# A change to a kernel

A Trainium2 kernel in raw Bass. Each change is traced through the code before it is run; then its result is given, and at the end why.

## The inputs

From the reference program:

~~~python
D_MODEL = 1024
BATCH = 1
SEQ = 2048
DEPTH = 1
CHUNK = 64
N_META = 16
PREFIX_LEN = 128
HEAD_DIM = 64
A_HEADS = 8
A_KV_HEADS = 2
A_GROUP = A_HEADS // A_KV_HEADS
WINDOW = 128
WINDOW_CHUNKS = WINDOW // CHUNK
B_HEADS = 8
Q_BLOCK = 128
D_MIX = (A_HEADS + B_HEADS) * HEAD_DIM
N_BUCKETS = 32
MAX_DISTANCE = 128
N_GROUPS = 4
EXPERTS_PER_GROUP = 8
N_EXPERTS = N_GROUPS * EXPERTS_PER_GROUP
TOP_K_IN_GROUP = 2
D_EXPERT = 512
MOE_BLOCK = 128
LN_EPS = 1e-5
DN_ALPHA = (2 * DEPTH) ** 0.25
DN_BETA = (8 * DEPTH) ** -0.25
N_IN = 2 * A_HEADS * 0 + A_HEADS * HEAD_DIM + 2 * A_KV_HEADS * HEAD_DIM + 3 * B_HEADS * HEAD_DIM + B_HEADS
kernel_name = "hybrid_swa_sink_fox_hmoe_block"
_drawn_inputs = setup_inputs
def setup_inputs(seed: int = 0) -> dict:
    key = jax.random.key(seed)
    ks = jax.random.split(key, 24)
    f32 = jnp.float32
    def nrm(k, shape, scale):
        return jax.random.normal(k, shape, f32) * scale
    return {
        'x': nrm(ks[0], (BATCH, SEQ, D_MODEL), 1.0),
        'meta': nrm(ks[1], (N_META, D_MODEL), 1.0),
        'ln_in_g': 1.0 + nrm(ks[2], (D_MODEL,), 0.02),
        'ln_in_b': nrm(ks[3], (D_MODEL,), 0.02),
        'rel_bias': nrm(ks[4], (N_BUCKETS, A_HEADS), 0.5),
        'w_in': nrm(ks[5], (DEPTH, D_MODEL, N_IN), D_MODEL ** -0.5),
        'b_f': jnp.linspace(1.0, 6.0, B_HEADS, dtype=f32)[None, :] + nrm(ks[6], (DEPTH, B_HEADS), 0.1),
        'sinks': nrm(ks[7], (DEPTH, A_HEADS), 0.5),
        'w_o': nrm(ks[8], (DEPTH, D_MIX, D_MODEL), D_MIX ** -0.5 * DN_BETA),
        'ln1_g': 1.0 + nrm(ks[9], (DEPTH, D_MODEL), 0.02),
        'ln1_b': nrm(ks[10], (DEPTH, D_MODEL), 0.02),
        'w_rg': nrm(ks[11], (DEPTH, D_MODEL, N_GROUPS), D_MODEL ** -0.5),
        'b_rg': nrm(ks[12], (DEPTH, N_GROUPS), 0.01),
        'w_re': nrm(ks[13], (DEPTH, D_MODEL, N_EXPERTS), D_MODEL ** -0.5),
        'b_re': nrm(ks[14], (DEPTH, N_EXPERTS), 0.01),
        'w_e_gate': nrm(ks[15], (DEPTH, N_EXPERTS, D_MODEL, D_EXPERT), D_MODEL ** -0.5),
        'w_e_up': nrm(ks[16], (DEPTH, N_EXPERTS, D_MODEL, D_EXPERT), D_MODEL ** -0.5),
        'w_e_down': nrm(ks[17], (DEPTH, N_EXPERTS, D_EXPERT, D_MODEL), D_EXPERT ** -0.5 * DN_BETA),
        'ln2_g': 1.0 + nrm(ks[18], (DEPTH, D_MODEL), 0.02),
        'ln2_b': nrm(ks[19], (DEPTH, D_MODEL), 0.02),
    }
def setup_inputs(seed=0):
    import zlib
    import numpy as np
    out = dict(_drawn_inputs(seed))
    spreads = {}
    factors = {'meta': 8.022,
     'sinks': 64.0,
     'b_rg': 7.108,
     'b_re': 19.711,
     'ln2_g': 8.469,
     'ln2_b': 8.271}
    for name, (base, spread) in spreads.items():
        noise = np.random.default_rng([zlib.crc32(name.encode()), seed]).standard_normal(out[name].shape)
        drawn = base * np.exp(spread * noise) if base else spread * noise
        out[name] = __import__('jax').numpy.asarray(drawn.astype(out[name].dtype))
    for name, factor in factors.items():
        out[name] = (out[name] * factor).astype(out[name].dtype)
    return out
~~~

## The kernel

This version passes the check below. Parts that the changes do not touch are left out, as marked.

~~~python
from contextlib import ExitStack
import concourse.bass as bass
from concourse import mybir
ALU = mybir.AluOpType
ACT = mybir.ActivationFunctionType
AX = mybir.AxisListType
F32 = mybir.dt.float32
F32R = mybir.dt.float32r
I32 = mybir.dt.int32
U32 = mybir.dt.uint32
P = 128
D = 1024
KT = D // P
SEQ = 2048
META = 16
TOK = SEQ + META
TILES = SEQ // P
HD = 64
A_HEADS = 8
A_KV = 2
# ... lines 21 to 32 left out
D_EXPERT = 512
# ... lines 34 to 43 left out
def wait(engine, sem, value):
    if isinstance(value, int) and value <= 0:
        return
    engine.wait_ge(sem, value)
class Space:
    def __init__(self, nc, ctx, phase, sems):
        self.nc, self.ctx, self.phase, self.sems = nc, ctx, phase, sems
        self.cleared = []
        ctx.callback(self.clear)
    def sb(self, name, shape, dt=F32):
        return self.ctx.enter_context(self.nc.sbuf_tensor(f"{self.phase}_{name}", shape, dt))
    def ps(self, name, shape, dt=F32):
        return self.ctx.enter_context(self.nc.psum_tensor(f"{self.phase}_{name}", shape, dt))
    def sem(self, name):
        self.cleared.append(self.nc.alloc_semaphore(name=f"{self.phase}_{name}"))
        return self.cleared[-1]
# ... lines 60 to 67 left out
def phase_project(nc, sems, ident, t, gates):
    with ExitStack() as ctx:
# ... lines 70 to 84 left out
        GW = GROUP_CHUNKS * P
        w_raw = m.sb("w_raw", [P, 2, KT, GW])
        w_hi = m.sb("w_hi", [P, 2, KT, GW], F32R)
        w_lo = m.sb("w_lo", [P, 2, KT, GW], F32R)
# ... lines 89 to 227 left out
        def _(act):
            def weights_high(sb, g):
# ... lines 230 to 235 left out
                nc.scalar.activation(w_hi[:, g % 2], w_raw[:, g % 2], ACT.Copy).then_inc(w_high, 1)
# ... lines 237 to 303 left out
        def _(dve):
            def weights_low(sb, g):
                G = GROUPS * sb + g
                dve.wait_ge(w_high, G + 1)
                nc.vector.tensor_tensor(w_lo[:, g % 2], w_raw[:, g % 2], w_hi[:, g % 2].bitcast(F32),
                                        ALU.subtract).then_inc(w_split, 1)
            def norm(tile, rows):
# ... lines 311 to 315 left out
                nc.vector.scalar_tensor_tensor(out=hrow[0:rows, slot], in0=xt[0:rows, slot],
                                               scalar=nmean[0:rows, slot:slot + 1], in1=gain[0:rows],
                                               op0=ALU.add, op1=ALU.mult).then_inc(normed, 1)
                dve.wait_ge(scaled, n + 1)
                dve.wait_ge(normed, n + 1)
                nc.vector.scalar_tensor_tensor(out=hrow[0:rows, slot], in0=hrow[0:rows, slot],
                                               scalar=rstd[0:rows, slot:slot + 1], in1=shift[0:rows],
                                               op0=ALU.mult, op1=ALU.add).then_inc(h_ready, 1)
            def turn_low(tile, out, high, src):
                dve.wait_ge(hT_high, tile[0] + 1)
                nc.vector.tensor_tensor(out, src, high.bitcast(F32), ALU.subtract).then_inc(hT_split, 1)
# ... lines 327 to 334 left out
            for j in range(4):
# ... lines 336 to 338 left out
                if j == 0:
                    weights_low(0, 0)
                    dve.wait_ge(wf_high, 1)
                    nc.vector.tensor_tensor(wf_lo[:, :, 0:B_HEADS], wf_raw[:], wf_hi[:, :, 0:B_HEADS].bitcast(F32),
                                            ALU.subtract).then_inc(wf_split, 1)
# ... lines 344 to 368 left out
        def _(pe):
# ... lines 370 to 387 left out
            def body(sb, first, last):
# ... lines 389 to 391 left out
                def turn_v(vi, c):
                    pe.wait_ge(chunk_out, CPS * sb + c + 1)
                    wait(pe, v_ready, 5 * sb + vi)
                    for j in range(4):
                        done = nc.tensor.transpose(ps_v[:, j * P:(j + 1) * P], vT[:, vi % 2, j * P:(j + 1) * P], ident[:])
                    done.then_inc(v_turned, 1)
                pe.wait_ge(hT_split, 1 + 4 * (sb + 1))
                for c in range(CPS):
# ... lines 400 to 408 left out
                    if first and (c in meta_chunks or c == CHUNKS):
                        i = meta_chunks.index(c) if c != CHUNKS else 10
                        done = products(ps_meta[:, i * META:(i + 1) * META], whi, wlo, mT_hi[:], mT_lo[:])
                        if c == CHUNKS:
                            done.then_inc(meta_done, 1)
# ... lines 414 to 419 left out
                if first:
# ... lines 421 to 425 left out
                    for i in range(4):
                        done = nc.tensor.transpose(ps_v[0:META, i * P:(i + 1) * P],
                                                   meta_out[:, meta_chunks.index(V_CHUNKS[i + 1])], ident[:])
                    done.then_inc(meta_turned, 1)
# ... lines 430 to 432 left out
    half = N_BUCKETS // 2
# ... lines 434 to 447 left out
def phase_window(nc, sems, ident, t, gates):
    with ExitStack() as ctx:
        m = Space(nc, ctx, "win", sems)
        PREV = META + CHUNK
        SPAN = PREV + P
# ... lines 453 to 466 left out
        tick = m.sb("tick", [1, 8])
# ... lines 468 to 649 left out
        def _(dve):
# ... lines 651 to 660 left out
            nc.vector.tensor_scalar(forget[:], forget[:], b_forget[:], None, ALU.add).then_inc(dstep, 1)
            dve.wait_ge(dstep, 1)
            nc.vector.tensor_scalar(fm[:], forget[:], 0.0, None, ALU.min).then_inc(dstep, 1)
            for kv in range(A_KV):
                dve.wait_ge(k_high, 2 * (kv + 1))
                for (src, dst), (_, high) in zip(windows(kv, k_lo), windows(kv, k_hi)):
                    nc.vector.tensor_tensor(dst, src, high.bitcast(F32), ALU.subtract).then_inc(k_split, 1)
            def queries_low(n, slot, use):
                dve.wait_ge(q_high, n + 1)
                nc.vector.tensor_tensor(q_two[HD:P, slot], q_raw[HD:P, slot], q_two[HD:P, slot].bitcast(F32),
                                        ALU.subtract).then_inc(q_split, 1)
            def add_bias(n, slot, use, half):
                add = bias0 if is_tile(n, 0) else bias
# ... lines 674 to 687 left out
                if half == 1:
                    wait(dve, sink_exp, n - 1)
                    nc.vector.tensor_tensor(gap[:, slot], sink[:], top[:, slot], ALU.subtract).then_inc(gapped, 1)
# ... lines 691 to 694 left out
            def sums(n, slot, use):
                dve.wait_ge(probs, A_HEADS * (n + 1))
                dve.wait_ge(sink_exp, n + 1)
                nc.vector.tensor_tensor(inv[:, slot], total[:, slot], esink[:, slot], ALU.add).then_inc(summed, 1)
# ... lines 699 to 713 left out
            nc.vector.tensor_tensor(forget[:], fa[:], fm[:], ALU.subtract).then_inc(dstep, 1)
            dve.wait_ge(dstep, 3)
            nc.vector.tensor_tensor_scan(fa[:], one[:].to_broadcast([B_HEADS, TOK]), forget[:], 0.0,
                                         ALU.mult, ALU.add).then_inc(dstep, 1)
# ... lines 718 to 739 left out
        def _(pe):
# ... lines 741 to 744 left out
            def scores(n, slot, use):
                pe.wait_ge(q_split, n + 1)
                for h in range(A_HEADS):
# ... lines 748 to 752 left out
                    done = nc.tensor.matmul(out, q_two[:, slot, h], window_of(k_lo, kv, n), start=False, stop=True)
                    if h % 2:
                        done.then_inc(s_done, 1)
            def turn(n, slot, use, i):
# ... lines 757 to 760 left out
                for j, h in enumerate(heads):
                    out = ps_pT[:, i % 2, j * P:(j + 1) * P]
                    if i % 2 == 0:
                        done = nc.tensor.transpose(out[0:PREV], s[:, slot, h, 0:PREV], ident[:])
                    else:
                        done = nc.tensor.transpose(out, s[:, slot, h, PREV:SPAN], ident[:])
                done.then_inc(p_turned, 1)
            def values(n, slot, use, kv):
# ... lines 769 to 773 left out
                cols = slice(kv * HD, (kv + 1) * HD)
# ... lines 775 to 777 left out
            def turn_back(n, slot, use):
                for kv in range(A_KV):
                    pe.wait_ge(oT_out, 2 * n + kv + 1)
                    for j in range(4):
                        done = nc.tensor.transpose(ps_o[kv][:, j * P:(j + 1) * P], oT[:, kv, j * P:(j + 1) * P], ident[:])
                    done.then_inc(o_turned, 1)
# ... lines 784 to 817 left out
def phase_forget(nc, sems, ident, t):
    with ExitStack() as ctx:
# ... lines 820 to 824 left out
        S_BANKS, T_BANKS = 3, 3
        P_SLOTS = 4
        SLOTS = 4
# ... lines 828 to 847 left out
        tick = m.sb("tick", [1, 8 * SLOTS])
# ... lines 849 to 912 left out
        def _(sp):
            def body(pair, last):
                for u in range(2):
                    head = 2 * pair + u
                    row = u * HD + pair * P
                    cols = bass.ds(A_KV * HD + row, HD)
# ... lines 919 to 929 left out
                    sp.dma_start(v_raw[:, 0:TILES], t["v"][0:SEQ, cols].rearrange("(b p) d -> p b d", p=P)
                                 ).then_inc(v_in, 16)
                    sp.dma_start(v_raw[0:META, TILES], t["v"][SEQ:TOK, cols]).then_inc(v_in, 16)
# ... lines 933 to 937 left out
        def _(pool):
# ... lines 939 to 943 left out
            def split_low(pair, u):
                head = 2 * pair + u
                pool.wait_ge(k_high, head + 1)
                nc.gpsimd.tensor_tensor(k_lo[:, u], k_raw[:], k_hi[:, u].bitcast(F32), ALU.subtract).then_inc(k_split, 1)
                pool.wait_ge(k_split, head + 1)
                pool.wait_ge(q_high, head + 1)
                nc.gpsimd.tensor_tensor(q_two[HD:P, u], q_raw[HD:P], q_two[HD:P, u].bitcast(F32),
                                        ALU.subtract).then_inc(q_split, 1)
                pool.wait_ge(q_split, head + 1)
                pool.wait_ge(v_high, head + 1)
                nc.gpsimd.tensor_tensor(v_lo[:, u], v_raw[:], v_hi[:, u].bitcast(F32), ALU.subtract).then_inc(v_split, 1)
# ... lines 955 to 969 left out
        def _(act):
# ... lines 971 to 980 left out
            def exponentials(pair, n, piece, first, width):
# ... lines 982 to 985 left out
                done = nc.scalar.activation(s[:, slot, first:first + width], s[:, slot, first:first + width], ACT.Exp,
                                            bias=ntop[:, slot:slot + 1], accum_out=total[:, n % (2 * SLOTS), piece:piece + 1])
                done.then_inc(probs, 1)
            def probabilities_high(pair, number, blocks):
                act.wait_ge(p_turned, GRS * pair + number + 1)
                wait(act, pv_group, GRS * pair + number + 1 - P_SLOTS)
                cols = slice(0, len(blocks) * P)
                nc.scalar.activation(pT_hi[:, number % P_SLOTS, cols], ps_pT[number % T_BANKS][:, cols],
# ... lines 994 to 1001 left out
            def body(pair, last):
                for x, _ in steps():
# ... lines 1004 to 1010 left out
                    for work, *which in interleaved(exps, high):
                        work(pair, *which)
                        if work is probabilities_high:
                            copy_output(pair, which[0] - COPY)
# ... lines 1015 to 1023 left out
        def _(dve):
            def add_bias(pair, n, number, key, width):
# ... lines 1026 to 1036 left out
                nc.vector.memset(tick[:, 8 * slot + c:8 * slot + c + 1], 0.0)
                nc.vector.tensor_tensor_reduce(out=s[:, slot, key:key + width], in0=ps_s[number % S_BANKS][:, 0:width],
                                               in1=ncum[:, u, key:key + width], scale=1.0, scalar=10 * MASK,
                                               op0=ALU.add, op1=ALU.max, accum_out=mx[:, slot, c:c + 1]
# ... lines 1041 to 1045 left out
            def probabilities_low(pair, number, blocks):
                dve.wait_ge(pT_high, GRS * pair + number + 1)
                slot, cols = number % P_SLOTS, slice(0, len(blocks) * P)
                nc.vector.tensor_tensor(pT_lo[:, slot, cols], ps_pT[number % T_BANKS][:, cols],
                                        pT_hi[:, slot, cols].bitcast(F32),
                                        ALU.subtract).then_inc(pT_split, 1)
            def outputs_of(pair, number):
# ... lines 1053 to 1058 left out
                nc.vector.tensor_reduce(inv[:, slot:slot + 1], total[:, n % (2 * SLOTS), 0:len(pieces(n))],
                                        AX.X, ALU.add).then_inc(summed, 1)
# ... lines 1061 to 1083 left out
        def _(pe):
            def scores(pair, n, number, key, width):
# ... lines 1086 to 1095 left out
                done = nc.tensor.matmul(bank[:, 0:width], q, k_lo[:, u, key:key + width], start=False,
                                        stop=masked >= key + width)
                if masked < key + width:
                    done = nc.tensor.matmul(bank[:, masked - key:width], ident_r[:],
                                            future_r[:, masked - P * i:key + width - P * i], start=False, stop=True)
                done.then_inc(s_done, 1)
            def turn(pair, n, number, blocks):
# ... lines 1103 to 1105 left out
                for j, (_, key, width) in enumerate(blocks):
                    done = nc.tensor.transpose(ps_pT[number % T_BANKS][0:width, j * P:(j + 1) * P],
                                               s[:, n % SLOTS, key:key + width], ident[:])
                done.then_inc(p_turned, 1)
            def values(pair, number):
# ... lines 1111 to 1119 left out
                for j, (b, _, width) in enumerate(blocks):
# ... lines 1121 to 1125 left out
                    done = nc.tensor.matmul(out, v_lo[0:width, u, b], high, start=False, stop=b == i + 1)
                done.then_inc(pv_group, 1)
# ... lines 1128 to 1148 left out
def phase_mix(nc, sems, ident, t, logits):
    with ExitStack() as ctx:
        m = Space(nc, ctx, "mix", sems)
        NR = N_GROUPS + N_EXPERTS
        gain = m.sb("gain", [P, D])
        shift = m.sb("shift", [P, D])
        w_raw = m.sb("w_raw", [P, 2, D])
        w_hi = m.sb("w_hi", [P, KT, D], F32R)
        w_lo = m.sb("w_lo", [P, KT, D], F32R)
# ... lines 1158 to 1215 left out
        def _(sp):
# ... lines 1217 to 1227 left out
            for k in range(KT):
                wait(sp, w_split, k - 1)
                sp.dma_start(w_raw[:, k % 2], t["w_o"][0, k * P:(k + 1) * P, :]).then_inc(w_in[k % 2], 16)
# ... lines 1231 to 1241 left out
        def _(act):
            for k in range(KT):
                act.wait_ge(w_in[k % 2], 16 * (k // 2 + 1))
                nc.scalar.activation(w_hi[:, k], w_raw[:, k % 2], ACT.Copy).then_inc(w_high, 1)
# ... lines 1246 to 1276 left out
        def _(dve):
            for k in range(KT):
                dve.wait_ge(w_high, k + 1)
                nc.vector.tensor_tensor(w_lo[:, k], w_raw[:, k % 2], w_hi[:, k].bitcast(F32), ALU.subtract).then_inc(w_split, 1)
            def turned_low(n, slot, use):
                dve.wait_ge(oT_high, n + 1)
                nc.vector.tensor_tensor(oT_lo[:, slot], ps_oT[:], oT_hi[:, slot].bitcast(F32), ALU.subtract).then_inc(oT_split, 1)
            def residual(n, slot, use):
                dve.wait_ge(h_in[slot], 16 * (use + 1))
                dve.wait_ge(mixed, n + 1)
                nc.vector.scalar_tensor_tensor(out=r[:, slot], in0=h[:, slot], scalar=ALPHA, in1=ps_mix[:],
                                               op0=ALU.mult, op1=ALU.add).then_inc(summed, 1)
            def norm(n, slot, use):
# ... lines 1290 to 1293 left out
                nc.vector.scalar_tensor_tensor(out=h1[:, slot], in0=r[:, slot], scalar=nmean[:, slot:slot + 1],
                                               in1=gain[:], op0=ALU.add, op1=ALU.mult).then_inc(normed, 1)
                dve.wait_ge(scaled, n + 1)
                dve.wait_ge(normed, n + 1)
                nc.vector.scalar_tensor_tensor(out=h1[:, slot], in0=h1[:, slot], scalar=rstd[:, slot:slot + 1],
                                               in1=shift[:], op0=ALU.mult, op1=ALU.add).then_inc(h1_ready, 1)
            def keep_logits(n, slot, use):
                dve.wait_ge(routed, n + 1)
                nc.vector.tensor_tensor(logits[:, bass.ds(n, 1), :].squeeze(1), ps_router[:, 0:NR], b_router[:],
                                        ALU.add).then_inc(logits_ready, 1)
# ... lines 1304 to 1316 left out
        def _(pe):
            def turn_o(n, slot, use):
                pe.wait_ge(o_in[slot], 16 * (use + 1))
                wait(pe, oT_split, n)
                for k in range(KT):
                    done = nc.tensor.transpose(ps_oT[:, k], o[:, slot, k * P:(k + 1) * P], ident[:])
                done.then_inc(o_turned, 1)
            def mix(n, slot, use):
                pe.wait_ge(oT_split, n + 1)
                wait(pe, summed, n)
                for c in range(D // 512):
                    out, cols = ps_mix[:, c * 512:(c + 1) * 512], slice(c * 512, (c + 1) * 512)
                    for k in range(KT):
                        nc.tensor.matmul(out, oT_hi[:, slot, k], w_hi[:, k, cols], start=k == 0, stop=False)
                        nc.tensor.matmul(out, oT_hi[:, slot, k], w_lo[:, k, cols], start=False, stop=False)
                        done = nc.tensor.matmul(out, oT_lo[:, slot, k], w_hi[:, k, cols], start=False, stop=k == KT - 1)
                done.then_inc(mixed, 1)
            def route(n, slot, use):
                pe.wait_ge(h1_ready, n + 1)
                wait(pe, h1T_ready, n)
                for k in range(KT):
                    done = nc.tensor.transpose(ps_hT[:, k], h1[:, slot, k * P:(k + 1) * P], ident[:])
                done.then_inc(h1_turned, 1)
                pe.wait_ge(h1T_ready, n + 1)
                wait(pe, logits_ready, n)
                for k in range(KT):
                    done = nc.tensor.matmul(ps_router[:, 0:NR], h1T[:, k], w_router[:, k], start=k == 0, stop=k == KT - 1)
                done.then_inc(routed, 1)
# ... lines 1345 to 1358 left out
def phase_route(nc, sems, ident, t, logits, route):
    with ExitStack() as ctx:
        m = Space(nc, ctx, "route", sems)
        T, G, E, X = TILES, N_GROUPS, PER_GROUP, N_EXPERTS
        left_g = m.sb("left_g", [P, G])
        left_x = m.sb("left_x", [P, X])
        before = m.sb("before", [P, P])
# ... lines 1366 to 1404 left out
        cleared = m.sem("cleared")
# ... lines 1406 to 1412 left out
        def _(sp):
            sp.wait_ge(consts, 10)
            sp.dma_start(t["row_token"].rearrange("(b p) a -> b (p a)", p=P), nobody[:]).then_inc(cleared, 16)
# ... lines 1416 to 1418 left out
        def _(pool):
# ... lines 1420 to 1440 left out
            pool.wait_ge(cleared, 16)
# ... lines 1442 to 1455 left out
        def _(dve):
# ... lines 1457 to 1473 left out
            v.tensor_tensor(gcand[:], gl, wide(gmax[:], G), ALU.subtract).then_inc(to_exp, 1)
            dve.wait_ge(exped, 1)
            then(v.tensor_reduce(gweight[:], gexp[:], AX.X, ALU.add))
            then(v.reciprocal(gweight[:], gweight[:]))
            then(v.tensor_scalar(hide[:], group[:], 1.0, -NEG, ALU.subtract, ALU.mult))
            for g in range(G):
                cols = slice(g * E, (g + 1) * E)
                v.tensor_tensor(el[:, :, cols], xl[:, :, cols], group[:, :, g:g + 1].to_broadcast([P, T, E]), ALU.mult)
            then(v.memset(first[:], 0.0))
            for g in range(G):
                cols = slice(g * E, (g + 1) * E)
                last = v.tensor_tensor(el[:, :, cols], el[:, :, cols], hide[:, :, g:g + 1].to_broadcast([P, T, E]), ALU.add)
            then(last)
            for i in range(2):
# ... lines 1488 to 1492 left out
                if i == 0:
                    then(v.scalar_tensor_tensor(out=el[:], in0=pick[0][:], scalar=10 * NEG, in1=el[:],
                                                op0=ALU.mult, op1=ALU.add))
            v.tensor_tensor(both[:], pick[0][:], pick[1][:], ALU.add).then_inc(both_ready, 1)
            v.tensor_tensor(den[:], top[1][:], top[0][:], ALU.subtract).then_inc(to_exp, 1)
            dve.wait_ge(exped, 2)
            then(v.tensor_scalar(den[:], ratio[:], 1.0, None, ALU.add))
# ... lines 1500 to 1503 left out
            for n in range(T):
                then(v.tensor_tensor(base[:, n + 1], base[:, n], ps_count[:, n], ALU.add))
            then(v.tensor_scalar(count_i[:], base[:, T], float(P - 1), None, ALU.add))
            then(v.tensor_scalar(count_i[:], count_i[:], P.bit_length() - 1, None, ALU.arith_shift_right))
            then(v.tensor_copy(blocks[:], count_i[:]))
            then(v.tensor_tensor_scan(ends[:], one_x[:], blocks[:], 0.0, ALU.mult, ALU.add))
            then(v.tensor_tensor(blocks[:], ends[:], blocks[:], ALU.subtract))
            then(v.tensor_scalar(blocks[:], blocks[:], float(P), None, ALU.mult))
            then(v.tensor_tensor(place[:], base[:, 0:T], ps_rank[:], ALU.add))
            then(v.tensor_tensor(place[:], place[:], row(blocks[:], X), ALU.add))
            for i in range(2):
                then(v.tensor_tensor(cand[:], place[:], pick[i][:], ALU.mult))
                then(v.tensor_reduce(row_f[:], cand[:], AX.X, ALU.add))
# ... lines 1517 to 1519 left out
            then(v.tensor_reduce(expert_f[:], passed[:], AX.X, ALU.add))
# ... lines 1521 to 1528 left out
            then(v.tensor_scalar(pairs_i[:], ends[0:1, X - 1:X], float(1 - 2 * LEAST_PAIRS), None, ALU.add))
# ... lines 1530 to 1534 left out
            then(v.tensor_tensor(route["tokens"][:, 0:ROWS], route["tokens"][:, 0:ROWS], codes, ALU.add))
# ... lines 1536 to 1538 left out
            pe.wait_ge(both_ready, 1)
            flat = both[:].rearrange("p t x -> p (t x)")
            nc.tensor.matmul(ps_rank[:].rearrange("p t x -> p (t x)"), before[:], flat, start=True, stop=True)
            nc.tensor.matmul(ps_count[:].rearrange("p t x -> p (t x)"), ones[:], flat, start=True,
                             stop=True).then_inc(counted, 1)
            pe.wait_ge(tok_in, 16)
            nc.tensor.transpose(ps_tok[:, 0:ROWS], rows_tok[:], ident[0:ROWS, 0:ROWS]).then_inc(tok_turned, 1)
def phase_experts(nc, sems, ident, t, route):
# ... lines 1547 to 1562 stand in the diff
        sig = m.sb("sig", [P, D_EXPERT])
        act_g = m.sb("act_g", [P, D_EXPERT])
        hid = m.sb("hid", [P, D_EXPERT])
        hT_hi = m.sb("hT_hi", [P, DT, P], F32R)
        hT_lo = m.sb("hT_lo", [P, DT, P], F32R)
        y = m.sb("y", [P, 2, D])
        ps_gu = m.ps("ps_gu", [P, 2, D_EXPERT])
        ps_y = m.ps("ps_y", [P, D])
        ps_x = m.ps("ps_x", [P, KT, P])
        ps_h = m.ps("ps_h", [P, DT, P])
# ... lines 1573 to 1584 stand in the diff
        x_turned = m.sem("x_turned")
        xT_high = m.sem("xT_high")
        xT_split = m.sem("xT_split")
        gu_used = m.sem("gu_used")
        dn_used = m.sem("dn_used")
        sigmoid = m.sem("sigmoid")
        silu = m.sem("silu")
        hidden = m.sem("hidden")
        h_turned = m.sem("h_turned")
        hT_high = m.sem("hT_high")
        hT_split = m.sem("hT_split")
# ... lines 1596 to 1615 stand in the diff
            body(0, 0, 0)
            body(1, 1, 0)
            body(2, 0, 1)
            body(3, 1, 1)
            with engine.Fori(2, pairs) as pair:
                body(2 * pair, 0, pair)
                body(2 * pair + 1, 1, pair)
            return pairs
        def is_block(b, number):
            return isinstance(b, int) and b == number
        def before(b, slot, use):
            return b - 1, 1 - slot, use if slot else use - 1
        def after(b, slot, use):
            return b + 1, 1 - slot, use + 1 if slot else use
        @block.sync
        def _(sp):
            def look_up(b):
                return (sp.value_load(route["expert"][0:1, bass.ds(b, 1)], min_val=0, max_val=N_EXPERTS - 1),
                        sp.value_load(route["fresh"][0:1, bass.ds(b, 1)], min_val=0, max_val=1))
            def fetch_gate_up(b):
# ... lines 1636 to 1714 stand in the diff
            def gu_highs(b, ks):
# ... lines 1716 to 1723 stand in the diff
                    if k % (DT // 2) == 0:
                        act.wait_ge(dn_in[k // (DT // 2)], 16 * (b + 1))
                    wait(act, dn_used, DT * (b - 1) + k + 1)
                    nc.scalar.activation(d_hi[:, k], d_raw[:, k], ACT.Copy).then_inc(dn_high, 1)
            def x_high(b, slot):
                act.wait_ge(x_turned, b + 1)
                wait(act, gu_used, KT * (b - 1))
                nc.scalar.activation(xT_hi[:, slot], ps_x[:], ACT.Copy).then_inc(xT_high, 1)
            def swish(b):
                act.wait_ge(gu_used, KT * (b + 1))
                wait(act, silu, b)
                nc.scalar.activation(sig[:], ps_gu[:, 0], ACT.Sigmoid).then_inc(sigmoid, 1)
            def hidden_high(b):
                act.wait_ge(h_turned, b + 1)
                wait(act, dn_used, DT * b)
                nc.scalar.activation(hT_hi[:], ps_h[:], ACT.Copy).then_inc(hT_high, 1)
            def output(b, slot, use):
                act.wait_ge(dn_used, DT * (b + 1))
# ... lines 1742 to 1758 stand in the diff
            dn_highs(2 * pairs - 1)
            output(2 * pairs - 1, 1, pairs - 1)
        @block.vector
        def _(dve):
            def pick_index(b, slot, use):
                wait(dve, x_in[slot], 16 * use)
                nc.vector.tensor_scalar(index[slot][:], route["tokens"][:, bass.ds(b, 1)], 0.0, None,
                                        ALU.add).then_inc(indexed, 1)
            def pick_code(b, slot, use):
                wait(dve, y_stored[slot], 16 * use)
                nc.vector.tensor_scalar(code[slot][:], route["codes"][:, bass.ds(b, 1)], 0.0, None,
# ... lines 1770 to 1784 stand in the diff
            def swish(b):
                dve.wait_ge(sigmoid, b + 1)
                nc.vector.tensor_tensor(act_g[:], ps_gu[:, 0], sig[:], ALU.mult).then_inc(silu, 1)
                dve.wait_ge(silu, b + 1)
                wait(dve, h_turned, b)
                nc.vector.tensor_tensor(hid[:], act_g[:], ps_gu[:, 1], ALU.mult).then_inc(hidden, 1)
            def hidden_low(b):
                dve.wait_ge(hT_high, b + 1)
                nc.vector.tensor_tensor(hT_lo[:], ps_h[:], hT_hi[:].bitcast(F32), ALU.subtract).then_inc(hT_split, 1)
# ... lines 1794 to 1811 stand in the diff
            dn_lows(2 * pairs - 1)
        @block.tensor
        def _(pe):
            def gate_up(b, slot):
# ... lines 1816 to 1834 stand in the diff
                        nc.tensor.matmul(out, hT_hi[:, k], d_lo[:, k, cols], start=False, stop=False)
                        done = nc.tensor.matmul(out, hT_lo[:, k], d_hi[:, k, cols], start=False, stop=k == DT - 1)
                    done.then_inc(dn_used, 1)
            def turn_x(b, slot, use):
                pe.wait_ge(x_in[slot], 16 * (use + 1))
                wait(pe, xT_split, b)
                for k in range(KT):
                    done = nc.tensor.transpose(ps_x[:, k], x[:, slot, k * P:(k + 1) * P], ident[:])
                done.then_inc(x_turned, 1)
            def turn_hidden(b):
                pe.wait_ge(hidden, b + 1)
                wait(pe, hT_split, b)
                for k in range(DT):
                    done = nc.tensor.transpose(ps_h[:, k], hid[:, k * P:(k + 1) * P], ident[:])
                done.then_inc(h_turned, 1)
            turn_x(0, 0, 0)
            def body(b, slot, use):
                gate_up(b, slot)
                turn_x(*after(b, slot, use))
                if not is_block(b, 0):
                    down(b - 1)
                turn_hidden(b)
            pairs = block_pairs(pe, body)
            down(2 * pairs - 1)
def phase_combine(nc, sems, t, route):
    with ExitStack() as ctx:
# ... lines 1861 to 1944 left out
        def _(dve):
            dve.wait_ge(const_in, 32)
            def add_experts(n, slot, use):
# ... lines 1948 to 1950 left out
                nc.vector.scalar_tensor_tensor(out=base[:, slot], in0=y0[:, slot], scalar=gates[0],
                                               in1=base[:, slot], op0=ALU.mult, op1=ALU.add).then_inc(first_added, 1)
                dve.wait_ge(first_added, n + 1)
                nc.vector.scalar_tensor_tensor(out=base[:, slot], in0=y1[:, slot], scalar=gates[1],
                                               in1=base[:, slot], op0=ALU.mult, op1=ALU.add).then_inc(added, 1)
            add_experts(0, 0, 0)
            def body(n, slot, use):
# ... lines 1958 to 1962 left out
                nc.vector.scalar_tensor_tensor(out=out[:, slot], in0=base[:, slot], scalar=nmean[:, slot:slot + 1],
                                               in1=gain[:], op0=ALU.add, op1=ALU.mult).then_inc(normed, 1)
                dve.wait_ge(scaled, n + 1)
                dve.wait_ge(normed, n + 1)
                nc.vector.scalar_tensor_tensor(out=out[:, slot], in0=out[:, slot], scalar=rstd[:, slot:slot + 1],
                                               in1=shift[:], op0=ALU.mult, op1=ALU.add).then_inc(ready, 1)
            tiles(dve, body)
def hybrid_block_kernel(nc, t):
    with ExitStack() as ctx:
# ... lines 1972 to 1976 left out
        ident = ctx.enter_context(nc.sbuf_tensor("ident", [P, P], F32))
        with ExitStack() as early:
            gate_rows = Space(nc, early, "gates", ctx)
# ... lines 1980 to 2014 left out
~~~

## The check

Each version is built for the chip and then run in the instruction-level simulator with its race detector on. The run must end, and the outputs must be finite and agree with the reference within bounds. A version can fail by a data race, a semaphore race, a deadlock, NaN or inf, wrong values, a read of memory that it has not written, or a refusal by the build. The simulator fills memory that was never written with NaN and refuses most reads of bytes that still belong to an earlier tile. The race detector takes semaphore waits and drains, with what follows from them, as order. Queue order serves between TensorE's matmuls and transposes, except in the row-tile case below; on another engine it does not order a compute instruction's write after an earlier compute instruction's read, whatever the distance. It also counts as data races, when nothing orders them, two engines on one PSUM bank and 32-partition quadrant, reads included; two matmuls from different row tiles of one tiling mode into one bank and quadrant; and two Pool instructions in which different Q7 cores both read or both write the same 16 partitions, the cores being counted from each operand's start partition. A wait on an engine's compute instruction covers its earlier compute instructions. Most reads of SBUF or PSUM bytes last written under another tensor's name are refused, padding included.

## Change 1, to the kernel above

~~~diff
--- before.py
+++ after.py
@@ -1547,16 +1547,16 @@
     with ExitStack() as ctx:
         m = Space(nc, ctx, "moe", sems)
         DT = D_EXPERT // P
-        RING = 4
         w_raw = m.sb("w_raw", [P, KT, 2, D_EXPERT])
         d_raw = m.sb("d_raw", [P, DT, D])
-        w_hi = m.sb("w_hi", [P, RING, 2 * D_EXPERT], F32R)
-        w_lo = m.sb("w_lo", [P, RING, 2 * D_EXPERT], F32R)
+        w_hi = m.sb("w_hi", [P, KT, 2 * D_EXPERT], F32R)
+        w_lo = m.sb("w_lo", [P, KT, 2 * D_EXPERT], F32R)
         d_hi = m.sb("d_hi", [P, DT, D], F32R)
         d_lo = m.sb("d_lo", [P, DT, D], F32R)
         index = [m.sb(f"index{i}", [P, 1], I32) for i in range(2)]
         code = [m.sb(f"code{i}", [P, 1], I32) for i in range(2)]
-        tick = m.sb("tick", [1, 1])
+        tick = m.sb("tick", [1, 2])
+        still = m.sb("still", [1, 1])
         x = m.sb("x", [P, 2, D])
         xT_hi = m.sb("xT_hi", [P, 2, KT, P], F32R)
         xT_lo = m.sb("xT_lo", [P, 2, KT, P], F32R)
@@ -1573,12 +1573,12 @@
         gu_in = [m.sem(f"gu_in{i}") for i in range(2)]
         dn_in = [m.sem(f"dn_in{i}") for i in range(2)]
         gu_high = m.sem("gu_high")
-        gu_split_dve = m.sem("gu_split_dve")
-        gu_split_pool = m.sem("gu_split_pool")
+        gu_split = m.sem("gu_split")
         dn_high = m.sem("dn_high")
-        dn_split_dve = m.sem("dn_split_dve")
-        dn_split_pool = m.sem("dn_split_pool")
+        dn_split = m.sem("dn_split")
         cleared = m.sem("cleared")
+        gathering = m.sem("gathering")
+        scattering = m.sem("scattering")
         indexed = m.sem("indexed")
         coded = m.sem("coded")
         x_in = [m.pool_dma_sem(f"x_in{i}") for i in range(2)]
@@ -1596,20 +1596,7 @@
         y_copied = m.sem("y_copied")
         y_stored = [m.pool_dma_sem(f"y_stored{i}") for i in range(2)]
         block = ctx.enter_context(nc.Block())
-        GU_POOL = [2, 5]
-        DN_POOL = [1]
-        GU_DVE = [k for k in range(KT) if k not in GU_POOL]
-        DN_DVE = [k for k in range(DT) if k not in DN_POOL]
-        GU_STEP = len(GU_DVE) // len(GU_POOL)
-        DN_STEP = len(DN_DVE) // len(DN_POOL)
-        def gu_count(b, k):
-            if k in GU_POOL:
-                return gu_split_pool, len(GU_DVE) * b + GU_STEP * (GU_POOL.index(k) + 1)
-            return gu_split_dve, len(GU_DVE) * b + GU_DVE.index(k) + 1
-        def dn_count(b, k):
-            if k in DN_POOL:
-                return dn_split_pool, len(DN_DVE) * b + DN_STEP * (DN_POOL.index(k) + 1)
-            return dn_split_dve, len(DN_DVE) * b + DN_DVE.index(k) + 1
+        EARLY = 6
         def block_pairs(engine, body):
             more = engine.value_load(route["more_pairs"][0:1, 0:1], min_val=0, max_val=ROWS // 2 - LEAST_PAIRS)
             pairs = engine.snap(more + LEAST_PAIRS)
@@ -1636,79 +1623,61 @@
                 expert, fresh = look_up(b)
                 for half in range(2):
                     ks = slice(half * KT // 2, (half + 1) * KT // 2)
-                    wait(sp, *gu_count(b - 1, KT // 2 * (half + 1) - 1))
-                    wait(sp, *gu_count(b - 1, GU_POOL[half]))
+                    wait(sp, gu_split, KT * (b - 1) + KT // 2 * (half + 1))
                     for j, name in enumerate(("w_e_gate", "w_e_up")):
                         src = t[name][0, bass.ds(expert, 1)].squeeze(0).rearrange("(k p) n -> p k n", p=P)
                         sp.dma_start(w_raw[:, ks, j], src[:, ks], cond=fresh).then_inc(gu_in[half], 16)
             def fetch_down(b):
                 expert, fresh = look_up(b)
-                wait(sp, *dn_count(b - 1, DT - 1))
-                wait(sp, *dn_count(b - 1, DN_POOL[-1]))
+                wait(sp, dn_split, DT * b)
                 for half in range(2):
                     ks = slice(half * DT // 2, (half + 1) * DT // 2)
                     src = t["w_e_down"][0, bass.ds(expert, 1)].squeeze(0).rearrange("(k p) n -> p k n", p=P)
                     sp.dma_start(d_raw[:, ks], src[:, ks], cond=fresh).then_inc(dn_in[half], 16)
             fetch_gate_up(0)
+            fetch_down(0)
+            fetch_gate_up(1)
             def body(b, slot, use):
-                fetch_gate_up(b + 1)
-                fetch_down(b)
+                if not is_block(b, 0):
+                    fetch_down(b)
+                fetch_gate_up(b + 2)
             block_pairs(sp, body)
         @block.gpsimd
         def _(pool):
-            def gather_waits(b):
+            def touch(which, sem, count):
+                wait(pool, sem, count)
+                nc.gpsimd.tensor_tensor(tick[:, which:which + 1], still[:], still[:], ALU.add).then_inc(sem, 1)
+            def gather(b, slot, use):
                 pool.wait_ge(indexed, b + 1)
                 wait(pool, x_turned, b - 1)
-            def gather(b, slot, use):
+                touch(0, gathering, b)
                 pool.indirect_dma_start(out=x[:, slot], out_offset=None, in_=t["h1"],
                                         in_offset=bass.IndirectOffsetOnAxis(ap=index[slot][:], axis=0),
                                         bounds_check=SEQ - 1, oob_is_err=False).then_inc(x_in[slot], 16)
-            def scatter_waits(b):
+            def scatter(b, slot):
                 pool.wait_ge(coded, b + 1)
                 pool.wait_ge(y_copied, b + 1)
-            def scatter(b, slot):
+                touch(1, scattering, b)
                 pool.indirect_dma_start(out=t["y"], in_=y[:, slot], in_offset=None,
                                         out_offset=bass.IndirectOffsetOnAxis(ap=code[slot][:], axis=0),
                                         bounds_check=2 * SEQ - 1, oob_is_err=False).then_inc(y_stored[slot], 16)
-            def gu_low(b, k):
-                pool.wait_ge(gu_high, KT * b + k + 1)
-                nc.gpsimd.tensor_tensor(w_lo[:, k % RING], w_raw[:, k].rearrange("p j n -> p (j n)"),
-                                        w_hi[:, k % RING].bitcast(F32), ALU.subtract).then_inc(gu_split_pool, GU_STEP)
-            def dn_low(b, k):
-                pool.wait_ge(dn_high, DT * b + k + 1)
-                nc.gpsimd.tensor_tensor(d_lo[:, k], d_raw[:, k], d_hi[:, k].bitcast(F32),
-                                        ALU.subtract).then_inc(dn_split_pool, DN_STEP)
-            nc.gpsimd.memset(tick[:], 0.0).then_inc(cleared, 1)
+            nc.gpsimd.memset(still[:], 0.0).then_inc(cleared, 1)
             nc.gpsimd.memset(x[:], 0.0).then_inc(cleared, 1)
             pool.wait_ge(cleared, 2)
-            gather_waits(0)
             gather(0, 0, 0)
-            gather_waits(1)
             gather(1, 1, 0)
             def body(b, slot, use):
-                if not is_block(b, 0):
-                    gather_waits(b + 1)
-                gu_low(b, GU_POOL[0])
+                if not (is_block(b, 0) or is_block(b, 1)):
+                    scatter(b - 2, slot)
                 if not is_block(b, 0):
                     gather(*after(b, slot, use))
-                early = is_block(b, 0) or is_block(b, 1)
-                if not early:
-                    scatter_waits(b - 2)
-                gu_low(b, GU_POOL[1])
-                if not early:
-                    scatter(b - 2, slot)
-                if not is_block(b, 0):
-                    dn_low(b - 1, DN_POOL[0])
             pairs = block_pairs(pool, body)
-            scatter_waits(2 * pairs - 2)
-            dn_low(2 * pairs - 1, DN_POOL[0])
             scatter(2 * pairs - 2, 0)
-            scatter_waits(2 * pairs - 1)
-            nc.gpsimd.tensor_tensor(tick[:], tick[:], tick[:], ALU.add)
             scatter(2 * pairs - 1, 1)
             for i in range(2):
                 pool.wait_ge(x_in[i], 16 * (pairs + 1 - i))
-                pool.wait_ge(gu_in[i], 32 * (2 * pairs + 1))
+                pool.wait_ge(gu_in[i], 32 * (2 * pairs + 2))
+                pool.wait_ge(dn_in[i], 16 * (2 * pairs))
                 pool.wait_ge(y_stored[i], 16 * pairs)
         @block.scalar
         def _(act):
@@ -1716,8 +1685,8 @@
                 for k in ks:
                     if k % (KT // 2) == 0:
                         act.wait_ge(gu_in[k // (KT // 2)], 32 * (b + 1))
-                    wait(act, gu_used, KT * b + k + 1 - RING)
-                    nc.scalar.activation(w_hi[:, k % RING], w_raw[:, k].rearrange("p j n -> p (j n)"),
+                    wait(act, gu_used, KT * (b - 1) + k + 1)
+                    nc.scalar.activation(w_hi[:, k], w_raw[:, k].rearrange("p j n -> p (j n)"),
                                          ACT.Copy).then_inc(gu_high, 1)
             def dn_highs(b):
                 for k in range(DT):
@@ -1742,17 +1711,17 @@
                 wait(act, y_stored[slot], 16 * use)
                 nc.scalar.activation(y[:, slot], ps_y[:], ACT.Copy).then_inc(y_copied, 1)
             x_high(0, 0)
+            gu_highs(0, range(KT))
             def body(b, slot, use):
-                gu_highs(b, range(0, KT // 2))
                 if not is_block(b, 0):
                     if not is_block(b, 1):
                         output(b - 2, slot, use - 1)
                     hidden_high(b - 1)
-                gu_highs(b, range(KT // 2, KT))
-                if not is_block(b, 0):
                     dn_highs(b - 1)
+                gu_highs(b + 1, range(0, EARLY))
                 swish(b)
                 x_high(b + 1, 1 - slot)
+                gu_highs(b + 1, range(EARLY, KT))
             pairs = block_pairs(act, body)
             output(2 * pairs - 2, 0, pairs - 1)
             hidden_high(2 * pairs - 1)
@@ -1770,15 +1739,14 @@
                                         ALU.add).then_inc(coded, 1)
             def gu_lows(b, ks):
                 for k in ks:
-                    if k in GU_DVE:
-                        dve.wait_ge(gu_high, KT * b + k + 1)
-                        nc.vector.tensor_tensor(w_lo[:, k % RING], w_raw[:, k].rearrange("p j n -> p (j n)"),
-                                                w_hi[:, k % RING].bitcast(F32), ALU.subtract).then_inc(gu_split_dve, 1)
+                    dve.wait_ge(gu_high, KT * b + k + 1)
+                    nc.vector.tensor_tensor(w_lo[:, k], w_raw[:, k].rearrange("p j n -> p (j n)"),
+                                            w_hi[:, k].bitcast(F32), ALU.subtract).then_inc(gu_split, 1)
             def dn_lows(b):
-                for k in DN_DVE:
+                for k in range(DT):
                     dve.wait_ge(dn_high, DT * b + k + 1)
                     nc.vector.tensor_tensor(d_lo[:, k], d_raw[:, k], d_hi[:, k].bitcast(F32),
-                                            ALU.subtract).then_inc(dn_split_dve, 1)
+                                            ALU.subtract).then_inc(dn_split, 1)
             def x_low(b, slot):
                 dve.wait_ge(xT_high, b + 1)
                 nc.vector.tensor_tensor(xT_lo[:, slot], ps_x[:], xT_hi[:, slot].bitcast(F32), ALU.subtract).then_inc(xT_split, 1)
@@ -1794,18 +1762,17 @@
             def body(b, slot, use):
                 if not is_block(b, 0):
                     pick_index(*after(b, slot, use))
-                gu_lows(b, range(0, KT // 2))
-                if not is_block(b, 0):
                     hidden_low(b - 1)
-                gu_lows(b, range(KT // 2, KT))
-                if not is_block(b, 0):
                     dn_lows(b - 1)
                     pick_code(*before(b, slot, use))
+                gu_lows(b + 1, range(0, EARLY))
                 swish(b)
                 x_low(b + 1, 1 - slot)
+                gu_lows(b + 1, range(EARLY, KT))
             pick_index(0, 0, 0)
             pick_index(1, 1, 0)
             x_low(0, 0)
+            gu_lows(0, range(KT))
             pairs = block_pairs(dve, body)
             pick_code(2 * pairs - 1, 1, pairs - 1)
             hidden_low(2 * pairs - 1)
@@ -1816,19 +1783,19 @@
                 pe.wait_ge(xT_split, b + 1)
                 wait(pe, hidden, b)
                 for k in range(KT):
-                    wait(pe, *gu_count(b, k))
+                    pe.wait_ge(gu_split, KT * b + k + 1)
                     for j in range(2):
                         out, cols = ps_gu[:, j], slice(j * D_EXPERT, (j + 1) * D_EXPERT)
-                        nc.tensor.matmul(out, xT_hi[:, slot, k], w_hi[:, k % RING, cols], start=k == 0, stop=False)
-                        nc.tensor.matmul(out, xT_hi[:, slot, k], w_lo[:, k % RING, cols], start=False, stop=False)
-                        done = nc.tensor.matmul(out, xT_lo[:, slot, k], w_hi[:, k % RING, cols],
+                        nc.tensor.matmul(out, xT_hi[:, slot, k], w_hi[:, k, cols], start=k == 0, stop=False)
+                        nc.tensor.matmul(out, xT_hi[:, slot, k], w_lo[:, k, cols], start=False, stop=False)
+                        done = nc.tensor.matmul(out, xT_lo[:, slot, k], w_hi[:, k, cols],
                                                 start=False, stop=k == KT - 1)
                     done.then_inc(gu_used, 1)
             def down(b):
                 pe.wait_ge(hT_split, b + 1)
                 wait(pe, y_copied, b)
                 for k in range(DT):
-                    wait(pe, *dn_count(b, k))
+                    pe.wait_ge(dn_split, DT * b + k + 1)
                     for j in range(D // 512):
                         out, cols = ps_y[:, j * 512:(j + 1) * 512], slice(j * 512, (j + 1) * 512)
                         nc.tensor.matmul(out, hT_hi[:, k], d_hi[:, k, cols], start=k == 0, stop=False)
~~~

### Trace

1. Hunks in order.
- `RING` goes; `w_hi`, `w_lo` grow from 4 to 8 slices; `tick` becomes [1,2]; new `still` [1,1].
- The `*_split_dve/pool` semaphores merge into `gu_split`, `dn_split`; new `gathering`, `scattering`.
- Counting helpers removed; `EARLY = 6`.
- SP: new split waits; prologue `fetch_gate_up(0)`, `fetch_down(0)`, `fetch_gate_up(1)`; body fetches down(b), gate_up(b+2).
- Pool: lows removed; `touch` precedes each indirect DMA; final waits changed.
- ACT: `gu_highs` indexes `k` with a new `gu_used` count; block b+1 is split inside body(b).
- DVE: takes all lows, same shift.
- PE: waits on `gu_split`, `dn_split`; index `k`.

2. SBUF per partition, in KiB. `w_raw` 8·2·512·4 B = 32, `d_raw` 16, `w_hi` 32, `w_lo` 32, `d_hi` 16, `d_lo` 16, `x` 8, `xT_hi` 8, `xT_lo` 8, `sig`+`act_g`+`hid` 6, `hT_hi`+`hT_lo` 4, `y` 8: 186. `ident` adds 0.5; the `route` tensors are left out. The Trainium skill, "SBUF — State Buffer", gives about 208 KiB usable after the descriptor scratch, so some 21 KiB remain for those. PSUM is unchanged.

3. Fetch counts, with N = 2·pairs blocks. `fetch_gate_up` runs for 0, 1 and b+2 for b = 0..N−1: N+2 fetches, 32 each per half, matching `32 * (2 * pairs + 2)`. `fetch_down` runs for 0..N−1, matching `16 * (2 * pairs)`. The last fetch, block N+1, waits for `gu_split` 8N+4 and 8N+8. DVE runs `gu_lows` for blocks 0..N, giving 8(N+1). Both are reachable.

4. Index range. `look_up(b + 2)` reads column N+1 of `route["expert"]` and `route["fresh"]`; the passing code read up to N. N may reach `ROWS`. The width of these tensors and their writer are left out. An overrun is neither shown nor excluded by the printed lines.

5. `w_raw` overwrite. Fetch b, half h waits `gu_split` ≥ 8(b−1)+4(h+1). For b=1: 4 and 8, the lows of block 0, slices 0–3 and 4–7. Each low waited `gu_high` ≥ 8b+k+1, so ACT's read of that slice is finished too. `fetch_down(b)` waits `dn_split` ≥ 4b, all lows of block b−1, each behind `dn_high`. Both write-after-read pairs are ordered.

6. Can increments of two fetches mix on `gu_in` or `dn_in`? ACT waits `gu_in[h]` ≥ 32(b+1). Fetch b+1, half h is issued only after lows of block b in that half, which follow ACT's wait. The same chain holds for `dn_in`: fetch b+1 needs `dn_split` 4(b+1), behind `act.wait_ge(dn_in[..], 16 * (b + 1))` for both halves. One fetch per semaphore is in flight.

7. `w_hi[:, k]` and `w_lo[:, k]`. High (b,k) waits `gu_used` ≥ 8(b−1)+k+1: PE's increment after slice k of block b−1, whose matmuls followed `gu_split` ≥ 8(b−1)+k+1, so DVE's read of the old `w_hi` is finished as well. For b=0 the value is k−7 ≤ 0 and `wait` skips; these are first writes. Low (b,k) follows high (b,k), hence the old readers of `w_lo`. PE reads after `gu_split` ≥ 8b+k+1. Increments come in k order: 0..5 then 6..7 on both engines, so count 8b+k+1 names slice k. `d_lo[:, 1]` now on DVE has the same chain through `dn_used`.

8. Deadlock, first trips. ACT `x_high(0)` needs `turn_x(0)`, gather 0, `pick_index(0)`: all free. Highs and lows of block 0 follow fetch 0. PE `gate_up(0)` raises `gu_used` to 8. ACT body 0: highs (1, 0..5) need `gu_in[0]` 64, `gu_in[1]` 64 (fetch 1, `gu_split` 8, met) and `gu_used` ≤ 6. `swish(0)` needs 8. `x_high(1)` needs `turn_x(1)`, which needs `xT_split` 1 and gather 1. DVE body 0: lows (1, 0..5), `swish(0)`, `x_low(1)`, lows 6..7. `turn_hidden(0)` follows `hidden` 1. Every wait is met.

9. Middle trip b=3. ACT: `output(1)` needs `dn_used` 8 from `down(1)` in PE body 2. `hidden_high(2)` needs `turn_hidden(2)`, behind DVE `swish(2)` in its body 2. `dn_highs(2)` needs `fetch_down(2)`: SP issues it in body 2 after `fetch_gate_up(3)` (needs `gu_split` 24, DVE body 1) and `dn_split` 8 (DVE body 2). Highs (4, ·) need `fetch_gate_up(4)` (`gu_split` 32, end of DVE body 2) and `gate_up(3)`, which needs `hidden` 3, `xT_split` 4, `gu_split` 32, all from DVE body 2. PE `turn_x(4)` needs gather 4 in Pool body 3, behind `scatter(1)`: `coded` 2 (DVE body 2), `y_copied` 2 (`output(1)`), `indexed` 5 (start of DVE body 3), `x_turned` 3. `output(1)` waits `y_stored[1]` ≥ 16·0; `pick_code(2)` needs `y_stored[0]` 16 from `scatter(0)` in Pool body 2, which needs `output(0)`. Each dependency points backward.

10. Last trip b=N−1. Highs (N, k) need `gu_used` up to 8N, given by `gate_up(N−1)`. Tail: `output(N−2)`, `hidden_high(N−1)`, `dn_highs(N−1)` need `fetch_down(N−1)`, issued before the last gate-up fetch and needing `dn_split` 4(N−1) from DVE's last body. Gathers 0..N give slot 0 pairs+1 and slot 1 pairs, matching `16 * (pairs + 1 - i)`. Scatters 0..N−1 give pairs per slot. The counts close.

11. `touch`. `still` is written by `memset(still[:], 0.0)` and `pool.wait_ge(cleared, 2)` precedes the first read. `tick` is only written now, so its dropped memset leaves no unwritten read. Gather b waits `gathering` ≥ b: touches 0..b−1 gave exactly b, which orders the rewrite of `tick[:, 0]`; `scattering` does likewise for column 1. All operands lie on partition 0, so no second Q7 core shares the partitions. The operands are fp32 SBUF, legal for Pool.

12. Gather and scatter waits. `gather` keeps `indexed` b+1 and `x_turned` b−1 (the slot's last reader, `turn_x(b−2)`); `scatter` keeps `coded` and `y_copied` b+1. They precede the touch and the DMA on the same queue. The removed Pool lows waited on `gu_high`/`dn_high`, which guarded only their own operands. `index[slot]` and `code[slot]` rewrites still wait `x_in` and `y_stored`.

13. Trailing work. The last ACT highs are covered by DVE lows, these by SP's wait for 8N+8, and that fetch by Pool's final `gu_in` wait. The increments of the last touches on `gathering` and `scattering` (values N+1 and N) have no waiter in the phase. `Space.clear` and the block's end are left out; the last `x_in`-independent increments such as `dn_used` are waited, so these two are the only new unwaited ones, and the printed lines show no clear racing them.

14. Skipped fetches. With `fresh` = 0 the DMA is conditional and `w_raw` keeps the previous block's expert. Fetches remain in block order, one block apart from their overwrite, so the highs of block b read expert(b). Block 0 of `d_raw` is fetched earlier with no wait, as a first write. Values are unchanged.

15. Weighing. No printed line yields a race, cycle or count mismatch. The riskiest new access is the early rewrite of `w_hi[:, k]` for block b+1 during `gate_up(b)`, closed by `wait(act, gu_used, KT * (b - 1) + k + 1)`. The open points are the lookup at column N+1 (step 4) and the unwaited touch increments (step 13), both resting on omitted lines. The version is expected to pass.

Verdict before the run: it passes the check (chance of passing: 66 in 100).

### Result

The version passed the check. It also gave the right result on a Trainium2 chip.

## Why change 1 passed

A near version failed with a data race:

~~~text
RaceCondition: Single-core race (core 0)
READ(moe_tick) without proper synchronization with prior op WRITE(moe_tick) which is Pool instruction #225, but this READ is only synchronized with Pool instructions through #224.
Prior Instruction I-17131 :  PL TensorTensor wait:S[moe_indexed]>=1 out=[dt.float32@moe_tick_set:[[1, 1], [1, 1]]] in=[dt.float32@moe_tick_set:[[1, 1], [1, 1]], dt.float32@moe_tick_set:[[1, 1], [1, 1]]] op=AluOpType.add 
Current Instruction I-17136 :  PL TensorTensor wait:S[moe_indexed]>=2 out=[dt.float32@moe_tick_set:[[1, 1], [1, 1]]] in=[dt.float32@moe_tick_set:[[1, 1], [1, 1]], dt.float32@moe_tick_set:[[1, 1], [1, 1]]] op=AluOpType.add 
~~~

From that version to this one:

~~~diff
--- before.py
+++ after.py
@@ -1556,5 +1556,6 @@
         index = [m.sb(f"index{i}", [P, 1], I32) for i in range(2)]
         code = [m.sb(f"code{i}", [P, 1], I32) for i in range(2)]
-        tick = m.sb("tick", [1, 1])
+        tick = m.sb("tick", [1, 2])
+        still = m.sb("still", [1, 1])
         x = m.sb("x", [P, 2, D])
         xT_hi = m.sb("xT_hi", [P, 2, KT, P], F32R)
@@ -1577,4 +1578,6 @@
         dn_split = m.sem("dn_split")
         cleared = m.sem("cleared")
+        gathering = m.sem("gathering")
+        scattering = m.sem("scattering")
         indexed = m.sem("indexed")
         coded = m.sem("coded")
@@ -1642,10 +1645,11 @@
         @block.gpsimd
         def _(pool):
-            def touch():
-                nc.gpsimd.tensor_tensor(tick[:], tick[:], tick[:], ALU.add)
+            def touch(which, sem, count):
+                wait(pool, sem, count)
+                nc.gpsimd.tensor_tensor(tick[:, which:which + 1], still[:], still[:], ALU.add).then_inc(sem, 1)
             def gather(b, slot, use):
                 pool.wait_ge(indexed, b + 1)
                 wait(pool, x_turned, b - 1)
-                touch()
+                touch(0, gathering, b)
                 pool.indirect_dma_start(out=x[:, slot], out_offset=None, in_=t["h1"],
                                         in_offset=bass.IndirectOffsetOnAxis(ap=index[slot][:], axis=0),
@@ -1654,9 +1658,9 @@
                 pool.wait_ge(coded, b + 1)
                 pool.wait_ge(y_copied, b + 1)
-                touch()
+                touch(1, scattering, b)
                 pool.indirect_dma_start(out=t["y"], in_=y[:, slot], in_offset=None,
                                         out_offset=bass.IndirectOffsetOnAxis(ap=code[slot][:], axis=0),
                                         bounds_check=2 * SEQ - 1, oob_is_err=False).then_inc(y_stored[slot], 16)
-            nc.gpsimd.memset(tick[:], 0.0).then_inc(cleared, 1)
+            nc.gpsimd.memset(still[:], 0.0).then_inc(cleared, 1)
             nc.gpsimd.memset(x[:], 0.0).then_inc(cleared, 1)
             pool.wait_ge(cleared, 2)
~~~

The weakest place was the dummy Pool instruction `touch` before each indirect DMA. In the near version it was `tensor_tensor(tick[:], tick[:], tick[:], ALU.add)` with no increment. I-17131 (`moe_indexed>=1`, gather 0) wrote `moe_tick`, and I-17136 (`moe_indexed>=2`, gather 1) read it. The `indexed` wait orders Pool after VectorE only, so the read was synchronized through #224, likely the last memset under `cleared`, and not through the writer, #225.

The rule comes from the message and the check: a Pool read of an earlier Pool write needs a wait or an explicit drain, and queue order does not count.

Here `touch` reads only `still`, which is written once by `memset(still[:], 0.0)` and ordered by `pool.wait_ge(cleared, 2)`. The touches before gathers and before scatters write separate columns of `tick`, and `wait(pool, sem, count)` holds touch b until touches 0..b−1 have raised `gathering` or `scattering` to b. A version with `still` but without these waits is not shown.

The original kernel had the same self-add once, behind the `cleared` wait, with no other writer of `tick` after the memset. The near version's race touches a value that no output uses, with all operands on one partition; no run of it on a chip is shown.

The other shifted access, `w_hi[:, k]` for block b+1, is held by `wait(act, gu_used, KT * (b - 1) + k + 1)`.

The trace in hindsight. Step 11 closed the place where the near version broke: `still` behind `cleared` 2, and `gathering` or `scattering` ≥ b. Steps 3, 5 to 7 and 10 closed the shifted counts. Step 15 ranked `w_hi[:, k]` as riskiest, while the only failure shown was at `touch`. Steps 2, 4 and 13 rested on left-out lines: the size of the `route` tensors, the lookup at column N+1, and `Space.clear` against the last touch increments. The pass settles that the space fits. It settles the lookup and the clear for the block count these inputs give; N = `ROWS` is not shown to have run.

To carry over. When a dummy Pool instruction moves from a single use into a helper called on every trip, check whether it reads bytes that its previous call wrote. Check also that a semaphore raised by that previous call, or by a later compute instruction of its engine, is waited on, or that an explicit drain stands between, since a wait on another engine's semaphore orders the pair only if that increment itself follows from the previous call.
